# Finer-grained start-up of the first weight strip: split loads, per-slice handoff between engines, and a reordered opening schedule

A Trainium2 kernel in raw Bass, reviewed for correctness before it was run.

## The reference

~~~python
import jax
import jax.numpy as jnp
from jax import lax
import numpy as np
D_MODEL = 1024
BATCH = 1
SEQ = 512
DEPTH = 2
PLE_DIM = 256
HEAD_DIM = 64
CHUNK = 128
A_HEADS = 4
A_WIDTH = A_HEADS * HEAD_DIM
B_HEADS = 6
B_WIDTH = B_HEADS * HEAD_DIM
RET_THETA = 10000.0
C_HEADS = 6
C_KV_HEADS = 2
C_GROUP = C_HEADS // C_KV_HEADS
C_WIDTH = C_HEADS * HEAD_DIM
C_KV_WIDTH = C_KV_HEADS * HEAD_DIM
WINDOW = 128
ROPE_THETA = 500000.0
ROPE_DIM = HEAD_DIM // 4
MIX_WIDTH = A_WIDTH + B_WIDTH + C_WIDTH
IN_SIZES = (A_WIDTH, A_WIDTH, B_WIDTH, B_WIDTH, B_WIDTH, B_WIDTH, C_WIDTH, C_KV_WIDTH, C_KV_WIDTH)
IN_WIDTH = 2 * A_WIDTH + 4 * B_WIDTH + C_WIDTH + 2 * C_KV_WIDTH
D_FF = ((8 * D_MODEL + 3 * 256 - 1) // (3 * 256)) * 256
EPS = 1e-6
NEG_INF = -1e30
kernel_name = 'hymba_style_gmlp_retention_swa_hybrid'
def rms_norm(x, w):
    xf = x.astype(jnp.float32)
    y = xf * lax.rsqrt(jnp.mean(xf * xf, axis=-1, keepdims=True) + EPS)
    return (y * w.astype(jnp.float32)).astype(x.dtype)
def head_norm(x):
    xf = x.astype(jnp.float32)
    mu = jnp.mean(xf, axis=-1, keepdims=True)
    var = jnp.mean(jnp.square(xf - mu), axis=-1, keepdims=True)
    return (xf - mu) * lax.rsqrt(var + EPS)
def rope(x, rot_dim, theta):
    s = x.shape[1]
    half = rot_dim // 2
    inv = 1.0 / (theta ** (jnp.arange(half, dtype=jnp.float32) / half))
    ang = jnp.arange(s, dtype=jnp.float32)[:, None] * inv[None, :]
    cos = jnp.cos(ang)[None, :, None, :]
    sin = jnp.sin(ang)[None, :, None, :]
    xr = x[..., :rot_dim].astype(jnp.float32)
    x1, x2 = xr[..., :half], xr[..., half:]
    rot = jnp.concatenate([x1 * cos - x2 * sin, x2 * cos + x1 * sin], axis=-1).astype(x.dtype)
    return jnp.concatenate([rot, x[..., rot_dim:]], axis=-1)
def split_cols(t, sizes):
    out, start = [], 0
    for s in sizes:
        out.append(t[..., start:start + s])
        start += s
    return out
def gmlp_mixer(u, v, ln_w, ln_b, w_s, b_s):
    b, s, _ = u.shape
    nc = s // CHUNK
    u = jax.nn.gelu(u)
    v = jax.nn.gelu(v)
    vn = head_norm(v.reshape(b, s, A_HEADS, HEAD_DIM)).reshape(b, s, A_WIDTH)
    vn = (vn * ln_w.astype(jnp.float32) + ln_b.astype(jnp.float32)).astype(v.dtype)
    vc = vn.reshape(b, nc, CHUNK, A_HEADS, HEAD_DIM)
    causal = jnp.tril(jnp.ones((CHUNK, CHUNK), dtype=bool))
    ws = jnp.where(causal[None], w_s, 0.0)
    mixed = jnp.einsum('hts,bcshd->bcthd', ws, vc) + b_s.T[None, None, :, :, None]
    return u * mixed.reshape(b, s, A_WIDTH)
def retention_mixer(q, k, v, g, gn_w):
    b, s, _ = q.shape
    nc = s // CHUNK
    f32 = jnp.float32
    q = rope(q.reshape(b, s, B_HEADS, HEAD_DIM), HEAD_DIM, RET_THETA).astype(f32)
    k = rope(k.reshape(b, s, B_HEADS, HEAD_DIM), HEAD_DIM, RET_THETA).astype(f32) * (HEAD_DIM ** -0.5)
    v = v.reshape(b, s, B_HEADS, HEAD_DIM).astype(f32)
    gamma = 1.0 - 2.0 ** (-5.0 - jnp.arange(B_HEADS, dtype=f32))
    log_g = jnp.log(gamma)
    idx = jnp.arange(CHUNK, dtype=f32)
    diff = idx[:, None] - idx[None, :]
    d_intra = jnp.where(diff[None] >= 0,
                        jnp.exp(jnp.maximum(diff, 0.0)[None] * log_g[:, None, None]), 0.0)
    d_to_end = jnp.exp((CHUNK - 1 - idx)[:, None] * log_g[None, :])
    d_from_start = jnp.exp((idx + 1.0)[:, None] * log_g[None, :])
    d_chunk = jnp.exp(CHUNK * log_g)
    qc = q.reshape(b, nc, CHUNK, B_HEADS, HEAD_DIM)
    kc = k.reshape(b, nc, CHUNK, B_HEADS, HEAD_DIM)
    vc = v.reshape(b, nc, CHUNK, B_HEADS, HEAD_DIM)
    sc = jnp.einsum('bcthd,bcshd->bchts', qc, kc) * d_intra[None, None]
    o_intra = jnp.einsum('bchts,bcshe->bcthe', sc, vc)
    kv = jnp.einsum('bcshd,sh,bcshe->bchde', kc, d_to_end, vc)
    def step(state, kv_c):
        return state * d_chunk[None, :, None, None] + kv_c, state
    init = jnp.zeros((b, B_HEADS, HEAD_DIM, HEAD_DIM), f32)
    _, prev = lax.scan(step, init, jnp.moveaxis(kv, 1, 0))
    prev = jnp.moveaxis(prev, 0, 1)
    o_cross = jnp.einsum('bcthd,bchde->bcthe', qc, prev) * d_from_start[None, None, :, :, None]
    o = (o_intra + o_cross).reshape(b, s, B_HEADS, HEAD_DIM)
    o = head_norm(o).reshape(b, s, B_WIDTH) * gn_w.astype(f32)
    return (jax.nn.silu(g.astype(f32)) * o).astype(g.dtype)
def swa_sink_mixer(q, k, v, sinks):
    b, s, _ = q.shape
    nc = s // CHUNK
    q = rope(q.reshape(b, s, C_HEADS, HEAD_DIM), ROPE_DIM, ROPE_THETA)
    k = rope(k.reshape(b, s, C_KV_HEADS, HEAD_DIM), ROPE_DIM, ROPE_THETA)
    v = v.reshape(b, s, C_KV_HEADS, HEAD_DIM)
    qb = q.reshape(b, nc, CHUNK, C_KV_HEADS, C_GROUP, HEAD_DIM)
    def banded(t):
        tb = t.reshape(b, nc, CHUNK, C_KV_HEADS, HEAD_DIM)
        prev = jnp.pad(tb[:, :-1], ((0, 0), (1, 0), (0, 0), (0, 0), (0, 0)))
        return jnp.concatenate([prev, tb], axis=2)
    kb, vb = banded(k), banded(v)
    sc = jnp.einsum('bcqhgd,bckhd->bchgqk', qb, kb).astype(jnp.float32) * (HEAD_DIM ** -0.5)
    qpos = jnp.arange(CHUNK)[:, None] + CHUNK
    kpos = jnp.arange(2 * CHUNK)[None, :]
    rel = qpos - kpos
    in_window = (rel >= 0) & (rel < WINDOW)
    first_pad = (jnp.arange(nc)[:, None, None] == 0) & (kpos < CHUNK)[None]
    mask = in_window[None] & ~first_pad
    sc = jnp.where(mask[None, :, None, None], sc, NEG_INF)
    sink = jnp.broadcast_to(sinks.astype(jnp.float32).reshape(1, 1, C_KV_HEADS, C_GROUP, 1, 1),
                            sc.shape[:-1] + (1,))
    probs = jax.nn.softmax(jnp.concatenate([sc, sink], axis=-1), axis=-1)[..., :-1]
    o = jnp.einsum('bchgqk,bckhd->bcqhgd', probs.astype(vb.dtype), vb)
    return o.reshape(b, s, C_WIDTH)
def setup_inputs(seed: int = 0) -> dict:
    key = jax.random.key(seed)
    ks = jax.random.split(key, 19)
    f32 = jnp.float32
    def nrm(k, shape, scale):
        return jax.random.normal(k, shape, f32) * scale
    def gain(k, shape):
        return 1.0 + 0.1 * jax.random.normal(k, shape, f32)
    return {
        'x': nrm(ks[0], (BATCH, SEQ, D_MODEL), 1.0),
        'p': nrm(ks[1], (DEPTH, BATCH, SEQ, PLE_DIM), 1.0),
        'norm_mix_pre': gain(ks[2], (DEPTH, D_MODEL)),
        'w_in': nrm(ks[3], (DEPTH, D_MODEL, IN_WIDTH), D_MODEL ** -0.5),
        'gmlp_ln_w': gain(ks[4], (DEPTH, A_WIDTH)),
        'gmlp_ln_b': nrm(ks[5], (DEPTH, A_WIDTH), 0.02),
        'gmlp_ws': nrm(ks[6], (DEPTH, A_HEADS, CHUNK, CHUNK), CHUNK ** -0.5),
        'gmlp_bs': 1.0 + nrm(ks[7], (DEPTH, A_HEADS, CHUNK), 0.1),
        'ret_gn_w': gain(ks[8], (DEPTH, B_WIDTH)),
        'attn_sinks': nrm(ks[9], (DEPTH, C_HEADS), 0.5),
        'w_out': nrm(ks[10], (DEPTH, MIX_WIDTH, D_MODEL), MIX_WIDTH ** -0.5),
        'norm_mix_post': gain(ks[11], (DEPTH, D_MODEL)),
        'norm_ffn_pre': gain(ks[12], (DEPTH, D_MODEL)),
        'w_ffn_in': nrm(ks[13], (DEPTH, D_MODEL, 2 * D_FF), D_MODEL ** -0.5),
        'w_ffn_out': nrm(ks[14], (DEPTH, D_FF, D_MODEL), D_FF ** -0.5),
        'norm_ffn_post': gain(ks[15], (DEPTH, D_MODEL)),
        'w_ple_gate': nrm(ks[16], (DEPTH, D_MODEL, D_MODEL), D_MODEL ** -0.5),
        'w_ple_proj': nrm(ks[17], (DEPTH, PLE_DIM, D_MODEL), PLE_DIM ** -0.5),
        'ple_norm': gain(ks[18], (DEPTH, D_MODEL)),
    }
def reference(x, p, norm_mix_pre, w_in, gmlp_ln_w, gmlp_ln_b, gmlp_ws, gmlp_bs, ret_gn_w,
              attn_sinks, w_out, norm_mix_post, norm_ffn_pre, w_ffn_in, w_ffn_out,
              norm_ffn_post, w_ple_gate, w_ple_proj, ple_norm):
    for i in range(DEPTH):
        h = rms_norm(x, norm_mix_pre[i])
        proj = h @ w_in[i]
        a_u, a_v, b_q, b_k, b_v, b_g, c_q, c_k, c_v = split_cols(proj, IN_SIZES)
        y_a = gmlp_mixer(a_u, a_v, gmlp_ln_w[i], gmlp_ln_b[i], gmlp_ws[i], gmlp_bs[i])
        y_b = retention_mixer(b_q, b_k, b_v, b_g, ret_gn_w[i])
        y_c = swa_sink_mixer(c_q, c_k, c_v, attn_sinks[i])
        mix = jnp.concatenate([y_a, y_b, y_c], axis=-1) @ w_out[i]
        x = x + rms_norm(mix, norm_mix_post[i])
        h = rms_norm(x, norm_ffn_pre[i])
        gate, up = split_cols(h @ w_ffn_in[i], (D_FF, D_FF))
        f = (jax.nn.silu(gate) * up) @ w_ffn_out[i]
        x = x + rms_norm(f, norm_ffn_post[i])
        ple = rms_norm(p[i] @ w_ple_proj[i], ple_norm[i])
        x = x + jax.nn.sigmoid(x @ w_ple_gate[i]) * ple
    return x
_drawn_inputs = setup_inputs
def setup_inputs(seed=0):
    import zlib
    import numpy as np
    out = dict(_drawn_inputs(seed))
    spreads = {}
    factors = {'gmlp_ln_b': 6.022, 'attn_sinks': 3.251}
    for name, (base, spread) in spreads.items():
        noise = np.random.default_rng([zlib.crc32(name.encode()), seed]).standard_normal(out[name].shape)
        drawn = base * np.exp(spread * noise) if base else spread * noise
        out[name] = jnp.asarray(drawn.astype(out[name].dtype))
    for name, factor in factors.items():
        out[name] = (out[name] * factor).astype(out[name].dtype)
    return out
~~~

## The kernel before

This version passed the check below.

Parts that the change does not touch are left out, as marked.

~~~python
import numpy as np
import concourse.bass as bass
from concourse import mybir
F32 = mybir.dt.float32
F32R = mybir.dt.float32r
BF16 = mybir.dt.bfloat16
I32 = mybir.dt.int32
ALU = mybir.AluOpType
ACT = mybir.ActivationFunctionType
AX = mybir.AxisListType
P = 128
D = 1024
S = 512
TILES = S // P
KD = D // P
HD = 64
A_HEADS = 4
B_HEADS = 6
C_HEADS = 6
BW = B_HEADS * HD
AW = A_HEADS * HD
FF = 2816
FCH = FF // P
PLE = 256
EPS = 1e-6
NEG = -1e30
SLOTS = 3
RAWS = 3
PIECE = 1024
GROUPS = {
# ... lines 31 to 38 left out
GNAMES = list(GROUPS)
# ... lines 40 to 50 left out
STRIPS = plan_strips()
NS = len(STRIPS)
SIDX = {s: i for i, s in enumerate(STRIPS)}
# ... lines 54 to 71 left out
def plan_schedule(depth):
# ... lines 73 to 79 left out
    def mm(strip, m, lay=None):
        add("mm", strip, m, lay=lay)
    def close(strip):
        add("conv", SIDX[strip] + SLOTS)
    def tail(pair, renew, after):
        lay = layer + (after == "mix")
        for m in range(TILES):
            mm(pair[0], m)
            if m >= 1:
                add(*renew, m - 1)
            if m >= 2 and after != "mix":
                add("T", after, m - 2, lay=lay)
            if m >= 1 and after == "ffn":
                add("pre", after, m - 1, lay=lay)
            if m == TILES - 1:
                close(pair[0])
            mm(pair[1], m)
            if m >= 1 and after == "mix" and lay < depth:
                add("T", after, m - 1, lay=lay)
                if m < TILES - 1:
                    add("pre", after, m - 1, lay=lay)
    for m, stage in ((0, "T"), (0, "conv"), (1, "T"), (0, "pre")):
        add("conv", 0) if stage == "conv" else add(stage, "mix", m)
    for layer in range(depth):
        if layer == 0:
            mm(ins[0], 0)
            add("T", "mix", 2)
            add("conv", 1)
            add("pre", "mix", 1)
            mm(ins[0], 1)
            add("T", "mix", 3)
            add("conv", 2)
            add("pre", "mix", 2)
            mm(ins[0], 2)
            add("pre", "mix", 3)
            mm(ins[1], 0)
            mm(ins[1], 1)
            mm(ins[0], 3)
            close(ins[0])
        at = plan_mixers()
        u = 4
        for s in ins[1:]:
            for m in range(TILES):
                if u >= 6:
                    mm(s, m)
                for e in at.pop(u, ()):
                    add(*e)
                u += 1
            close(s)
        mm(o[0], 0)
        for e in at.pop(52):
            add(*e)
# ... lines 132 to 144 left out
        close(o[1])
        tail(o[2:], ("post", "mix"), "ffn")
        add("post", "mix", 3)
        close(o[3])
        mm(f[0], 0)
        add("T", "ffn", 2)
        add("pre", "ffn", 3)
        mm(f[1], 0)
        add("T", "ffn", 3)
# ... lines 154 to 180 left out
        for s in g[:2]:
            for m in range(TILES):
                mm(s, m)
            close(s)
        tail(g[2:], ("gated",), "mix")
        nxt = layer + 1
        if nxt < depth:
# ... lines 188 to 190 left out
            mm(ins[0], 1, nxt)
            add("T", "mix", 3, lay=nxt)
            add("pre", "mix", 2, lay=nxt)
            add("pre", "mix", 3, lay=nxt)
            mm(ins[0], 2, nxt)
            mm(ins[1], 0, nxt)
            mm(ins[1], 1, nxt)
            mm(ins[0], 3, nxt)
            add("conv", SIDX[ins[0]] + SLOTS, lay=nxt)
        else:
            add("gated", 3)
    return ev
ACT_EVAC = ["ckv", "cq", "bv", "a", "bg"]
DVE_EVAC = ["bk", "bq"]
POSTS = ["mix", "ffn", "ple"]
TSTAGES = ["mix", "ffn", "gate"]
# ... lines 207 to 224 left out
TABLE_COLS = {}
# ... lines 226 to 230 left out
TABLE_W = _at
def build_trunk(nc, depth, x_in, p_t, pre_mix, w_in, ln_w, ln_b, ws_t, bs_t, gn_w, sinks, w_out,
                post_mix, pre_ffn, w_ffn_in, w_ffn_out, post_ffn, w_gate, w_ple, ple_norm,
                table, later, out):
    KB = 1024
    BASE = (nc.sbuf_base + 31) // 32 * 32
# ... lines 237 to 242 left out
    mid_lo = place("mid_lo", [P, FCH, S], F32R, 92)
    raw = [place(f"raw{i}", [P, PIECE], F32, 136 + 4 * i) for i in range(RAWS)]
    w_hi = [place(f"w_hi{i}", [P, 2 * PIECE], F32R, 148 + 8 * i) for i in range(SLOTS)]
    w_lo = [place(f"w_lo{i}", [P, 2 * PIECE], F32R, 172 + 8 * i) for i in range(SLOTS)]
# ... lines 247 to 324 left out
    gvar = small(4)
    gvt = small(4)
    gr = [small(4) for _ in range(2)]
    banks = [nc.alloc_psum_tensor(f"bank{i}", [P, 512], F32) for i in range(8)]
    sems = {}
    def sem(name):
        sems[name] = nc.alloc_semaphore(name)
        return sems[name]
    x_loaded = [sem(f"x_loaded{m}") for m in range(TILES)]
    raw_loaded = [sem(f"raw_loaded{i}") for i in range(RAWS)]
    table_loaded = sem("table_loaded")
    ident_loaded = sem("ident_loaded")
    consts_loaded = sem("consts_loaded")
    params_loaded = sem("params_loaded")
    ws_loaded = sem("ws_loaded")
    post_w_loaded = sem("post_w_loaded")
    pre_w_loaded = sem("pre_w_loaded")
    mix_col_loaded = sem("mix_col_loaded")
    ple_w_loaded = sem("ple_w_loaded")
    p_loaded = sem("p_loaded")
    stored = sem("stored")
    hi_ready = sem("hi_ready")
    lo_ready = sem("lo_ready")
    mm_done = sem("mm_done")
    x_T = sem("x_T")
    h_hi_ready = sem("h_hi_ready")
    h_lo_ready = sem("h_lo_ready")
    post_sq = sem("post_sq")
    post_r = sem("post_r")
    x_new = sem("x_new")
    ple_ready = sem("ple_ready")
    pre_sq = sem("pre_sq")
    pre_r = sem("pre_r")
    xn_ready = sem("xn_ready")
    evac_act = sem("evac_act")
    evac_dve = sem("evac_dve")
    ck_roped = sem("ck_roped")
    cq_roped = sem("cq_roped")
    b_roped = sem("b_roped")
    v_summed = sem("v_summed")
    v_ready = sem("v_ready")
    state_zero = sem("state_zero")
    swa_T = sem("swa_T")
# ... lines 368 to 414 left out
    schedule = plan_schedule(depth)
    order_mm = {(layer, *e[1:]): i for i, (layer, e) in enumerate(
        [entry for entry in schedule if entry[1][0] == "mm"])}
    last_use = {layer * NS + SIDX[strip]: i for (layer, strip, _), i in order_mm.items()}
# ... lines 419 to 449 left out
        if gname in ACT_EVAC:
            return evac_act, layer * 4 * len(ACT_EVAC) + 4 * ACT_EVAC.index(gname) + m + 1
        return evac_dve, layer * 4 * len(DVE_EVAC) + 4 * DVE_EVAC.index(gname) + m + 1
    def pieces(g):
        layer, (kind, name, i) = g // NS, STRIPS[g % NS]
        def view(w, k0, kn, c0, cn):
            return w[layer, k0 * P:(k0 + kn) * P, c0:c0 + cn].rearrange("(k p) c -> p k c", p=P)
        if kind == "in":
            c0, width = GROUPS[name]
            kn = KD // (1 if width == 256 else 2)
            return [view(w_in, i * kn + j * kn // 2, kn // 2, c0, width) for j in range(2)]
        if kind == "ffn":
            return [view(w_ffn_in, 0, KD, j * FF + i * P, P) for j in range(2)]
        w = {"out": w_out, "fo": w_ffn_out, "gate": w_gate, "ple": w_ple}[kind]
        return [view(w, 2 * i + j, 1, 0, D) for j in range(2)]
    def piece_size(g):
        kind, name, _ = STRIPS[g % NS]
        return GROUPS[name][1] * (4 if GROUPS[name][1] == 256 else 2) if kind == "in" else PIECE
    QUARTERS = [slice(q * D // 4, (q + 1) * D // 4) for q in range(4)]
    def ends(layer, m):
        return layer == depth - 1 and m == TILES - 1
    def in_parts(g, j):
        kind, name, i = STRIPS[g % NS]
        n = piece_size(g)
        if kind == "out" and 2 <= 2 * i + j < 5:
            return [(slice(0, n), gn_col[:, 2 * i + j - 2:2 * i + j - 1])]
        if kind != "in":
            return [(slice(0, n), None)]
        width = GROUPS[name][1]
        kn = n // width
        k0 = (i * 2 + j) * kn
        return [(slice(k * width, (k + 1) * width), mix_col[:, k0 + k:k0 + k + 1]) for k in range(kn)]
    def swa_bank(c, g):
        return banks[4 + 2 * (c % 2) + g]
    def ret_y_bank(c):
        return banks[7] if c < TILES - 1 else banks[5]
    with nc.Block() as block:
        @block.sync
        def _(sp):
            def load_x(m):
                sp.dma_start(x[:, m, :], x_in[m * P:(m + 1) * P, :]).then_inc(x_loaded[m], 16)
            sp.dma_start(tab[:, 0:P], table[:, 0:P]).then_inc(ident_loaded, 16)
            load_x(0)
            sp.dma_start(mix_col[:], pre_mix[0]).then_inc(mix_col_loaded, 16)
            for g in range(depth * NS):
                layer, s = divmod(g, NS)
                if s == 3:
                    if layer:
                        sp.wait_ge(mm_done, used_count((layer - 1) * NS + SIDX[("gate", None, 0)]))
                        sp.wait_ge(x_new, x_count(layer - 1, "ffn", 3))
                    sp.dma_start(wsT[:], ws_t[layer]).then_inc(ws_loaded, 16)
                    sp.dma_start(bs, bs_t[layer]).then_inc(params_loaded, 16)
                    sp.dma_start(snk, sinks[layer:layer + 1, :].partition_broadcast(P)).then_inc(params_loaded, 16)
                    sp.dma_start(gn_col[:], gn_w[layer]).then_inc(params_loaded, 16)
                    sp.dma_start(lnw[:], ln_w[layer:layer + 1, :].partition_broadcast(P)).then_inc(params_loaded, 16)
                    sp.dma_start(lnb[:], ln_b[layer:layer + 1, :].partition_broadcast(P)).then_inc(params_loaded, 16)
                if s == SIDX[("ffn", None, 0)]:
                    sp.wait_ge(ret_o, (layer + 1) * TILES)
                    sp.dma_start(post_w[:], post_mix[layer:layer + 1, :].partition_broadcast(P)).then_inc(post_w_loaded, 16)
                    sp.dma_start(pre_w[:], pre_ffn[layer:layer + 1, :].partition_broadcast(P)).then_inc(pre_w_loaded, 16)
                if s == SIDX[("ffn", None, 6)]:
                    sp.wait_ge(x_new, x_count(layer, "mix", 3))
                    sp.dma_start(post_w[:], post_ffn[layer:layer + 1, :].partition_broadcast(P)).then_inc(post_w_loaded, 16)
                if s == SIDX[("ple", None, 0)]:
                    sp.wait_ge(mm_done, used_count(layer * NS + SIDX[("fo", None, 5)]))
                    sp.dma_start(ple_w[:], ple_norm[layer:layer + 1, :].partition_broadcast(P)).then_inc(ple_w_loaded, 16)
                    if layer + 1 < depth:
                        sp.dma_start(mix_col[:], pre_mix[layer + 1]).then_inc(mix_col_loaded, 16)
                    sp.dma_start(p_raw[:], p_t[layer].rearrange("(k p) t -> p k t", p=P)).then_inc(p_loaded, 16)
                n = piece_size(g)
                for j, view in enumerate(pieces(g)):
                    q = 2 * g + j
                    if q >= RAWS:
                        sp.wait_ge(lo_ready, q - RAWS + 1)
                    dst = raw[q % RAWS][:, 0:n].rearrange("p (k c) -> p k c", k=view.shape[1])
                    sp.dma_start(dst, view).then_inc(raw_loaded[q % RAWS], 16)
                    if q == 1:
                        load_x(1)
                    if q == 2:
                        load_x(2)
                        sp.dma_start(tab[:, P:TABLE_W], table[:, P:TABLE_W]).then_inc(table_loaded, 16)
                        load_x(3)
                        sp.dma_start(later_m[:], later).then_inc(consts_loaded, 16)
            for m in range(TILES - 1):
                sp.wait_ge(x_new, x_count(depth - 1, "gate", m))
                sp.dma_start(out[m * P:(m + 1) * P, :], x[:, m, :]).then_inc(stored, 16)
            for q, cols in enumerate(QUARTERS):
                sp.wait_ge(last_x, q + 1)
                sp.dma_start(out[S - P:S, cols], x[:, TILES - 1, cols]).then_inc(stored, 16)
            sp.wait_ge(stored, 16 * (TILES - 1 + len(QUARTERS)))
        @block.tensor
        def _(pe):
            def mm3(out_ap, a_hi, a_lo, b_hi, b_lo, start, stop):
                pe.matmul(out_ap, a_hi, b_hi, start=start, stop=False, skip_group_check=True)
                pe.matmul(out_ap, a_hi, b_lo, start=False, stop=False, skip_group_check=True)
                return pe.matmul(out_ap, a_lo, b_hi, start=False, stop=stop, skip_group_check=True)
            def ts(m):
                return slice(m * P, (m + 1) * P)
            def mm_in(layer, g, strip, m):
                _, name, i = strip
                width = GROUPS[name][1]
                n = 1 if width == 256 else 2
                kn = KD // n
                if i == 0:
                    gi = GNAMES.index(name)
                    if gi:
                        pe.wait_ge(*evac(layer, GNAMES[gi - 1], m))
                    else:
                        pe.wait_ge(h_lo_ready, t_count(layer, "mix", m))
                hi = w_hi[g % SLOTS][:, 0:kn * width].rearrange("p (k c) -> p k c", k=kn)
                lo = w_lo[g % SLOTS][:, 0:kn * width].rearrange("p (k c) -> p k c", k=kn)
                for k in range(kn):
                    if k % (kn // 2) == 0:
                        pe.wait_ge(lo_ready, 2 * g + 1 + k // (kn // 2))
                    kk = i * kn + k
                    last = mm3(banks[m][:, 0:width], h_hi[:, kk, ts(m)], h_lo[:, kk, ts(m)],
                               hi[:, k, :], lo[:, k, :], kk == 0, kk == KD - 1)
                return last
            def mm_rows(a_hi, a_lo, k0, g, m, first, final):
                for k in range(2):
                    for half in range(2):
                        c = slice(k * D + half * 512, k * D + half * 512 + 512)
                        last = mm3(banks[2 * m + half][:, :], a_hi[:, k0 + k, ts(m)], a_lo[:, k0 + k, ts(m)],
                                   w_hi[g % SLOTS][:, c], w_lo[g % SLOTS][:, c],
                                   first and k == 0, final and k == 1)
                return last
            def mm_end(g):
                for half in range(2):
                    for k in range(2):
                        c = slice(k * D + half * 512, k * D + half * 512 + 512)
                        last = mm3(banks[2 * (TILES - 1) + half][:, :], h_hi[:, KD - 2 + k, ts(TILES - 1)],
                                   h_lo[:, KD - 2 + k, ts(TILES - 1)], w_hi[g % SLOTS][:, c], w_lo[g % SLOTS][:, c],
                                   False, k == 1)
                    if half == 0:
                        last.then_inc(last_half, 1)
                return last
            def mm_ffn(layer, g, strip, m):
                j = strip[2]
                cols = slice(0, S) if m is None else slice(m * S // 2, (m + 1) * S // 2)
                for part in range(2):
                    for k in range(KD):
                        c = slice(part * PIECE + k * P, part * PIECE + (k + 1) * P)
                        last = mm3(banks[2 * (j % 4) + part][:, cols], w_hi[g % SLOTS][:, c],
                                   w_lo[g % SLOTS][:, c], h_hi[:, k, cols], h_lo[:, k, cols],
                                   k == 0, k == KD - 1)
                return last
            def block_of(layer, strip, m):
                g = layer * NS + SIDX[strip]
                kind, _, i = strip
                if kind != "in":
                    pe.wait_ge(lo_ready, 2 * (g + 1))
                if kind == "in":
                    last = mm_in(layer, g, strip, m)
# ... lines 603 to 632 left out
                else:
                    if i == 0:
                        pe.wait_ge(ple_ready, layer * TILES + m + 1)
                    if i == 3 and ends(layer, m):
                        last = mm_end(g)
                    else:
                        last = mm_rows(h_hi, h_lo, 2 * i, g, m, i == 0, i == 3)
                last.then_inc(mm_done, 1)
            def transposes(layer, stage, m):
                src = x[:, m, :]
                if stage == "gate":
                    pe.wait_ge(x_new, x_count(layer, "ffn", m))
                elif stage == "mix" and layer == 0:
                    pe.wait_ge(x_loaded[m], 16)
                elif stage == "mix":
                    pe.wait_ge(x_new, x_count(layer - 1, "gate", m))
                else:
# ... lines 650 to 661 left out
            for layer, e in schedule:
# ... lines 663 to 725 left out
                elif kind == "ret_T":
# ... lines 727 to 731 left out
                    else:
                        pe.wait_ge(y_lo_ready, y_count(layer, ("swa_yT", 2)))
                    for i, src in enumerate((bk, bq)):
                        for j in range(3):
                            last = pe.transpose(banks[4 + i][:, j * P:(j + 1) * P],
# ... lines 737 to 747 left out
                elif kind == "ret_o":
# ... lines 749 to 753 left out
                    for j in range(3):
# ... lines 755 to 757 left out
                        for g in range(2):
                            cols = slice(j * P + g * HD, j * P + (g + 1) * HD)
                            last = pe.matmul(banks[4][:, cols], scm[:, g, j, :], bv[:, c, cols],
                                             start=(c == 0), stop=True, skip_group_check=True)
                    last.then_inc(ret_o, 1)
# ... lines 763 to 779 left out
                elif kind == "gmlp_mix":
# ... lines 781 to 783 left out
                    for hh in range(A_HEADS):
                        col = (hh % 2) * TILES * HD
                        last = pe.matmul(banks[6 + hh // 2][:, col:col + TILES * HD], wsT[:, hh, :],
                                         vn[:, :, hh * HD:(hh + 1) * HD], start=True, stop=True,
                                         skip_group_check=True)
                    last.then_inc(gm_mix, 1)
                elif kind == "gmlp_yT":
                    pe.wait_ge(gm_ya, layer + 1)
                    for k in range(2):
                        for c in range(TILES):
                            last = pe.transpose(banks[6 + k][:, c * P:(c + 1) * P],
                                                uv[:, c, k * P:(k + 1) * P], T_("ident"))
                        last.then_inc(y_T, 1)
        @block.scalar
        def _(act):
            def y_split(layer, e, bank, dst):
                n = y_count(layer, e)
                act.wait_ge(y_T, n)
                act.activation(dst, bank, ACT.Copy).then_inc(y_hi_ready, 1)
            def conv(g):
                if g >= depth * NS:
                    return
                n = piece_size(g)
                if g >= SLOTS:
                    act.wait_ge(mm_done, used_count(g - SLOTS))
                for j in range(2):
                    q = 2 * g + j
                    act.wait_ge(raw_loaded[q % RAWS], 16 * (q // RAWS + 1))
                    if j == 0 and g % NS == 0:
                        act.wait_ge(mix_col_loaded, 16 * (g // NS + 1))
                    if j == 0 and STRIPS[g % NS] == ("out", None, 2):
                        act.wait_ge(params_loaded, 16 * 5 * (g // NS + 1))
                    for cols, col in in_parts(g, j):
                        last = act.activation(w_hi[g % SLOTS][:, j * n + cols.start:j * n + cols.stop],
                                              raw[q % RAWS][:, cols], ACT.Copy,
                                              scale=1.0 if col is None else col)
                    last.then_inc(hi_ready, 1)
            squares = [0, 0]
            def after_squares():
                if squares[0]:
                    act.wait_ge(pre_sq, squares[0])
                if squares[1]:
                    act.wait_ge(post_sq, squares[1])
            def pre(layer, stage, m):
                n = pre_count(layer, stage, m)
                if layer == 0 and stage == "mix":
                    act.wait_ge(x_loaded[m], 16)
                elif stage == "mix":
                    act.wait_ge(x_new, x_count(layer - 1, "gate", m))
                else:
                    act.wait_ge(x_new, x_count(layer, "mix", m))
                if n > 2:
                    act.wait_ge(pre_r, n - 2)
                after_squares()
# ... lines 838 to 840 left out
            def split_T(layer, stage, m):
                for half in range(2):
                    dst = h_hi[:, 4 * half:4 * half + 4, m * P:(m + 1) * P]
                    act.wait_ge(x_T, t_count(layer, stage, m, half))
                    src = banks[2 * m + half][:, :].rearrange("p (k t) -> p k t", k=4)
                    act.activation(dst, src, ACT.Copy).then_inc(h_hi_ready, 1)
            for layer, e in schedule:
                kind = e[0]
                if kind == "conv":
                    conv(layer * NS + e[1])
                elif kind == "T":
                    split_T(layer, e[1], e[2])
                elif kind == "post":
                    _, stage, m = e
                    n = post_count(layer, stage, m)
                    strip = {"mix": ("out", None, 0), "ffn": ("fo", None, FCH // 2 - 1),
                             "ple": ("ple", None, 0)}[stage]
                    act.wait_ge(mm_done, mm_count(layer, strip, m))
# ... lines 859 to 864 left out
                    act.activation(junk[:, 512:D], banks[2 * m + 1][:, :], ACT.Square, scale=D ** -0.5,
                                   accum_out=ss_post[n % 2][:, 1:2]).then_inc(post_sq, 1)
                    if stage == "ffn" and m == 0:
                        act.wait_ge(p_loaded, 16 * (layer + 1))
                        act.activation(p_hi[:], p_raw[:], ACT.Copy).then_inc(p_hi_ready, 1)
                elif kind == "pre":
                    pre(layer, e[1], e[2])
                elif kind == "gated":
                    m = e[1]
# ... lines 874 to 877 left out
                    if ends(layer, m):
                        for q, cols in enumerate(QUARTERS):
                            if q == 0:
                                act.wait_ge(last_half, 1)
                            if q == 2:
                                act.wait_ge(mm_done, mm_count(layer, ("gate", None, 3), m))
                            act.activation(sig[:, cols], banks[2 * m + q // 2][:, (q % 2) * 256:(q % 2 + 1) * 256],
                                           ACT.Sigmoid).then_inc(last_sig, 1)
                        continue
# ... lines 887 to 915 left out
                elif kind == "swa_prev":
# ... lines 917 to 921 left out
                    act.activation(esink[c % 2], dsink[c % 2], ACT.Exp).then_inc(swa_exp, 1)
                elif kind == "swa_PT" and e[1]:
                    c = e[1]
                    act.wait_ge(swa_PT, layer * TILES + c + 1)
# ... lines 926 to 958 left out
                elif kind == "mm" and e[1][0] == "in":
# ... lines 960 to 964 left out
                    if name == "ckv":
                        act.wait_ge(pre_r, pre_count(layer, "mix", m))
                        act.activation(ck[:, m, :], banks[m][:, 0:P], ACT.Copy, scale=r_mix[m])
                        act.activation(cv[:, m, :, 0:HD], banks[m][:, P:2 * P].rearrange("p (g d) -> p g d", g=2),
# ... lines 969 to 985 left out
        def _(pool):
# ... lines 987 to 994 left out
            pool.wait_ge(pool_init, 3)
            def pre(layer, stage, m):
                n = pre_count(layer, stage, m)
                pool.wait_ge(pre_sq, n)
                if stage == "ffn" and xn_count(layer, m) > 2:
                    pool.wait_ge(xn_ready, xn_count(layer, m) - 2)
                if n > 1:
                    pool.wait_ge(pre_r, n - 1)
                step(pool.tensor_scalar(t_pre, ss_pre[n % 2], EPS, None, ALU.add))
                last = pool.tensor_tensor(r_mix[m] if stage == "mix" else r_pre[n % 2], t_pre, half_neg[:, 0:1],
                                          ALU.pow)
                last.then_inc(pre_r, 1)
                if stage == "mix":
                    h = slice(m * B_HEADS, (m + 1) * B_HEADS)
                    pool.wait_ge(pre_r, n)
# ... lines 1010 to 1013 left out
            for layer, e in schedule:
                kind = e[0]
                if kind == "post":
# ... lines 1017 to 1024 left out
                    pool.tensor_tensor(r_post[n % 2], t_post, half_neg[:, 0:1], ALU.pow).then_inc(post_r, 1)
                elif kind == "pre":
                    pre(layer, e[1], e[2])
                elif kind == "swa_cur" and e[1] == 0:
                    if layer:
                        pool.wait_ge(x_new, x_count(layer - 1, "ffn", 3))
                    pool.memset(state[:], 0.0).then_inc(state_zero, 1)
                    pool.wait_ge(ws_loaded, 16 * (layer + 1))
                    pool.affine_select(out=wsT[:], in_=wsT[:], compare_op=ALU.is_ge, fill=0.0, base=0,
                                       pattern=[[0, A_HEADS], [1, P]],
                                       channel_multiplier=-1).then_inc(ws_ready, 1)
                elif kind == "mm" and e[1] == group_final("bv"):
                    m = e[2]
                    pool.wait_ge(v_summed, layer * TILES + m + 1)
# ... lines 1039 to 1081 left out
                    pool.tensor_tensor(vn[:, m, :], vn[:, m, :], lnb[:], ALU.add).then_inc(gm_vn, 1)
        @block.vector
        def _(dve):
            counts = {}
            def done(ins, signal):
                counts[signal.name] = counts.get(signal.name, 0) + 1
                ins.then_inc(signal, 1)
                return signal, counts[signal.name]
            def landed(token):
                if token:
                    dve.wait_ge(*token)
            def step(ins):
                landed(done(ins, dve_step))
            def heads(ap, n):
                return ap.rearrange("p (h d) -> p h d", h=n)
            def conv(g):
                if g >= depth * NS:
                    return
                n = piece_size(g)
                for j in range(2):
                    q = 2 * g + j
                    dve.wait_ge(hi_ready, q + 1)
                    lo = w_lo[g % SLOTS][:, j * n:(j + 1) * n]
                    hi = w_hi[g % SLOTS][:, j * n:(j + 1) * n].bitcast(F32)
                    for cols, col in in_parts(g, j):
                        if col is None:
                            last = dve.tensor_tensor(lo, raw[q % RAWS][:, cols], hi, ALU.subtract)
                        else:
                            last = dve.scalar_tensor_tensor(out=lo[:, cols], in0=raw[q % RAWS][:, cols],
                                                            scalar=col, in1=hi[:, cols],
                                                            op0=ALU.mult, op1=ALU.subtract)
                    done(last, lo_ready)
            def pre(layer, m):
                n = pre_count(layer, "ffn", m)
                dve.wait_ge(pre_r, n)
                if xn_count(layer, m) > 2:
                    lay, r = divmod(xn_count(layer, m) - 3, TILES)
                    dve.wait_ge(x_T, t_count(lay, "ffn", r))
                dve.wait_ge(pre_w_loaded, 16 * (layer + 1))
                done(dve.scalar_tensor_tensor(out=xn[(xn_count(layer, m) - 1) % 2][:], in0=x[:, m, :],
                                              scalar=r_pre[n % 2], in1=pre_w[:], op0=ALU.mult, op1=ALU.mult), xn_ready)
            def rope_full(layer, which, m):
                dst = (bk, bq)[which]
                xr = banks[m][:, 0:BW].rearrange("p (h s d) -> p h s d", h=6, s=2)
                ar = rope_a[:].rearrange("p (h s d) -> p h s d", h=6, s=2)
                br = rope_b[:].rearrange("p (h s d) -> p h s d", h=6, s=2)
# ... lines 1128 to 1130 left out
                dve.tensor_tensor(ar, xr, cos, ALU.mult)
                landed(done(dve.tensor_tensor(br, xr, sin, ALU.mult), evac_dve))
                o = dst[:, m, :].rearrange("p (h s d) -> p h s d", h=6, s=2)
                dve.tensor_tensor(o[:, :, 0, :], ar[:, :, 0, :], br[:, :, 1, :], ALU.subtract)
                spent["rope"] = done(dve.tensor_tensor(o[:, :, 1, :], ar[:, :, 1, :], br[:, :, 0, :], ALU.add), b_roped)
            def rope_part(buf, n, m, signal):
                xr = heads(buf, n)[:, :, 0:16].rearrange("p h (s d) -> p h s d", s=2)
# ... lines 1138 to 1144 left out
                dve.tensor_tensor(xr[:, :, 0, :], ar[:, :, 0, :], br[:, :, 1, :], ALU.subtract)
                spent["rope"] = done(dve.tensor_tensor(xr[:, :, 1, :], ar[:, :, 1, :], br[:, :, 0, :], ALU.add), signal)
            def y_split(layer, e, bank, hi, lo):
                dve.wait_ge(y_hi_ready, y_count(layer, e))
                done(dve.tensor_tensor(lo, bank, hi.bitcast(F32), ALU.subtract), y_lo_ready)
            def mask3(ap):
                return ap[:, None, :].to_broadcast([P, 3, P])
            dve.wait_ge(pool_init, 3)
            spent = {}
            def split_T(layer, stage, m):
                for half in range(2):
# ... lines 1156 to 1158 left out
                    dve.wait_ge(h_hi_ready, t_count(layer, stage, m, half))
                    done(dve.tensor_tensor(lo, src, hi.bitcast(F32), ALU.subtract), h_lo_ready)
            for layer, e in schedule:
                kind = e[0]
                if kind == "conv":
                    conv(layer * NS + e[1])
                elif kind == "T":
                    split_T(layer, e[1], e[2])
                elif kind == "post":
# ... lines 1168 to 1171 left out
                    else:
                        dve.wait_ge(post_w_loaded, 16 * (2 * layer + (1 if stage == "mix" else 2)))
                    dve.wait_ge(post_r, n)
                    wrow = ple_w if stage == "ple" else post_w
                    if stage != "ple":
                        landed(spent.get("upd"))
                    for half in range(2):
                        c = slice(half * 512, half * 512 + 512)
                        dst = ple_n[:, m, c] if stage == "ple" else upd[:, c]
                        last = dve.scalar_tensor_tensor(out=dst, in0=banks[2 * m + half][:, :],
                                                        scalar=r_post[n % 2], in1=wrow[:, c],
                                                        op0=ALU.mult, op1=ALU.mult)
                    if stage == "ple":
                        done(last, ple_ready)
                    else:
                        step(last)
                        spent["upd"] = done(dve.tensor_tensor(x[:, m, :], x[:, m, :], upd[:], ALU.add), x_new)
                    if stage == "ffn" and m == 0:
                        dve.wait_ge(p_hi_ready, layer + 1)
                        done(dve.tensor_tensor(p_lo[:], p_raw[:], p_hi[:].bitcast(F32),
                                          ALU.subtract), p_lo_ready)
                elif kind == "pre":
                    if e[1] == "ffn":
                        pre(layer, e[2])
                elif kind == "gated":
                    m = e[1]
                    if ends(layer, m):
                        for q, cols in enumerate(QUARTERS):
                            dve.wait_ge(last_sig, q + 1)
                            step(dve.tensor_tensor(sig[:, cols], sig[:, cols], ple_n[:, m, cols], ALU.mult))
                            done(dve.tensor_tensor(x[:, m, cols], x[:, m, cols], sig[:, cols], ALU.add), last_x)
                        continue
                    dve.wait_ge(sig_ready, layer * TILES + m + 1)
                    dve.wait_ge(ple_ready, layer * TILES + m + 1)
                    step(dve.tensor_tensor(sig[:], sig[:], ple_n[:, m, :], ALU.mult))
                    done(dve.tensor_tensor(x[:, m, :], x[:, m, :], sig[:], ALU.add), x_new)
                elif kind == "mid":
                    j = e[1]
                    b = 2 * (j % 4) + 1
                    dve.wait_ge(silu_ready, layer * FCH + j + 1)
                    done(dve.tensor_tensor(banks[b][:, :], silu_g[:], banks[b][:, :], ALU.mult), prod_ready)
                    dve.wait_ge(mid_hi_ready, layer * FCH + j + 1)
                    done(dve.tensor_tensor(mid_lo[:, j, :], banks[b][:, :], mid_hi[:, j, :].bitcast(F32),
# ... lines 1215 to 1335 left out
_ORDER = ["x_in", "p_t", "pre_mix", "w_in", "ln_w", "ln_b", "ws_t", "bs_t", "gn_w", "sinks", "w_out",
          "post_mix", "pre_ffn", "w_ffn_in", "w_ffn_out", "post_ffn", "w_gate", "w_ple", "ple_norm",
          "table", "later"]
def kernel(x, p, norm_mix_pre, w_in, gmlp_ln_w, gmlp_ln_b, gmlp_ws, gmlp_bs, ret_gn_w, attn_sinks,
# ... lines 1340 to 1359 left out
    for name in _ORDER:
        a = np.ascontiguousarray(values[name])
        arrays[f"in_{name}"] = a
        args.append(nc.dram_tensor(f"in_{name}", a.shape, mybir.dt.from_np(a.dtype), kind="ExternalInput").ap())
    out = nc.dram_tensor("out", [S, D], F32, kind="ExternalOutput").ap()
# ... lines 1365 to 1368 left out
~~~

## The change

The change shortens the time before the first matmul. The two pieces of strip 0 are each loaded as two half DMAs, and the high/low split hands every 256-column slice onward by itself, the first three of each piece through `first_hi` and `first_lo`. The tensor engine can then begin with slice 0 while later slices are still being loaded or converted. The opening schedule also starts the first matmul block after only one tile's transposes and moves the other transposes behind it.

~~~diff
--- before.py
+++ after.py
@@ -97,17 +97,19 @@
             if m >= 1 and after == "mix" and lay < depth:
                 add("T", after, m - 1, lay=lay)
                 if m < TILES - 1:
                     add("pre", after, m - 1, lay=lay)
-    for m, stage in ((0, "T"), (0, "conv"), (1, "T"), (0, "pre")):
-        add("conv", 0) if stage == "conv" else add(stage, "mix", m)
+    add("T", "mix", 0)
+    add("conv", 0)
+    add("pre", "mix", 0)
     for layer in range(depth):
         if layer == 0:
             mm(ins[0], 0)
-            add("T", "mix", 2)
+            add("T", "mix", 1)
             add("conv", 1)
             add("pre", "mix", 1)
             mm(ins[0], 1)
+            add("T", "mix", 2)
             add("T", "mix", 3)
             add("conv", 2)
             add("pre", "mix", 2)
             mm(ins[0], 2)
@@ -342,8 +344,10 @@
     mix_col_loaded = sem("mix_col_loaded")
     ple_w_loaded = sem("ple_w_loaded")
     p_loaded = sem("p_loaded")
     stored = sem("stored")
+    first_hi = sem("first_hi")
+    first_lo = sem("first_lo")
     hi_ready = sem("hi_ready")
     lo_ready = sem("lo_ready")
     mm_done = sem("mm_done")
     x_T = sem("x_T")
@@ -467,8 +471,10 @@
         return GROUPS[name][1] * (4 if GROUPS[name][1] == 256 else 2) if kind == "in" else PIECE
     QUARTERS = [slice(q * D // 4, (q + 1) * D // 4) for q in range(4)]
     def ends(layer, m):
         return layer == depth - 1 and m == TILES - 1
+    def raw_count(q):
+        return 16 * (q // RAWS + 1 + (q % RAWS < 2))
     def in_parts(g, j):
         kind, name, i = STRIPS[g % NS]
         n = piece_size(g)
         if kind == "out" and 2 <= 2 * i + j < 5:
@@ -521,9 +527,13 @@
                     q = 2 * g + j
                     if q >= RAWS:
                         sp.wait_ge(lo_ready, q - RAWS + 1)
                     dst = raw[q % RAWS][:, 0:n].rearrange("p (k c) -> p k c", k=view.shape[1])
-                    sp.dma_start(dst, view).then_inc(raw_loaded[q % RAWS], 16)
+                    if q < 2:
+                        sp.dma_start(dst[:, 0:2, :], view[:, 0:2, :]).then_inc(raw_loaded[q], 16)
+                        sp.dma_start(dst[:, 2:4, :], view[:, 2:4, :]).then_inc(raw_loaded[q], 16)
+                    else:
+                        sp.dma_start(dst, view).then_inc(raw_loaded[q % RAWS], 16)
                     if q == 1:
                         load_x(1)
                     if q == 2:
                         load_x(2)
@@ -558,9 +568,13 @@
                         pe.wait_ge(h_lo_ready, t_count(layer, "mix", m))
                 hi = w_hi[g % SLOTS][:, 0:kn * width].rearrange("p (k c) -> p k c", k=kn)
                 lo = w_lo[g % SLOTS][:, 0:kn * width].rearrange("p (k c) -> p k c", k=kn)
                 for k in range(kn):
-                    if k % (kn // 2) == 0:
+                    if g == 0 and k % 4 < 3:
+                        pe.wait_ge(first_lo, k - k // 4 + 1)
+                    elif g == 0:
+                        pe.wait_ge(lo_ready, k // 4 + 1)
+                    elif k % (kn // 2) == 0:
                         pe.wait_ge(lo_ready, 2 * g + 1 + k // (kn // 2))
                     kk = i * kn + k
                     last = mm3(banks[m][:, 0:width], h_hi[:, kk, ts(m)], h_lo[:, kk, ts(m)],
                                hi[:, k, :], lo[:, k, :], kk == 0, kk == KD - 1)
@@ -807,14 +821,18 @@
                 if g >= SLOTS:
                     act.wait_ge(mm_done, used_count(g - SLOTS))
                 for j in range(2):
                     q = 2 * g + j
-                    act.wait_ge(raw_loaded[q % RAWS], 16 * (q // RAWS + 1))
+                    act.wait_ge(raw_loaded[q % RAWS], raw_count(q) - (16 if q < 2 else 0))
                     if j == 0 and g % NS == 0:
                         act.wait_ge(mix_col_loaded, 16 * (g // NS + 1))
                     if j == 0 and STRIPS[g % NS] == ("out", None, 2):
                         act.wait_ge(params_loaded, 16 * 5 * (g // NS + 1))
-                    for cols, col in in_parts(g, j):
+                    for i, (cols, col) in enumerate(in_parts(g, j)):
+                        if q < 2 and i:
+                            last.then_inc(first_hi, 1)
+                        if q < 2 and i == 2:
+                            act.wait_ge(raw_loaded[q], raw_count(q))
                         last = act.activation(w_hi[g % SLOTS][:, j * n + cols.start:j * n + cols.stop],
                                               raw[q % RAWS][:, cols], ACT.Copy,
                                               scale=1.0 if col is None else col)
                     last.then_inc(hi_ready, 1)
@@ -1099,12 +1117,19 @@
                     return
                 n = piece_size(g)
                 for j in range(2):
                     q = 2 * g + j
-                    dve.wait_ge(hi_ready, q + 1)
+                    if q >= 2:
+                        dve.wait_ge(hi_ready, q + 1)
                     lo = w_lo[g % SLOTS][:, j * n:(j + 1) * n]
                     hi = w_hi[g % SLOTS][:, j * n:(j + 1) * n].bitcast(F32)
-                    for cols, col in in_parts(g, j):
+                    for i, (cols, col) in enumerate(in_parts(g, j)):
+                        if q < 2 and i:
+                            done(last, first_lo)
+                        if q < 2 and i < 3:
+                            dve.wait_ge(first_hi, 3 * j + i + 1)
+                        elif q < 2:
+                            dve.wait_ge(hi_ready, q + 1)
                         if col is None:
                             last = dve.tensor_tensor(lo, raw[q % RAWS][:, cols], hi, ALU.subtract)
                         else:
                             last = dve.scalar_tensor_tensor(out=lo[:, cols], in0=raw[q % RAWS][:, cols],
~~~

## The check

The check is the build for the chip, then a run in the instruction-level simulator with its race detector on. The run must end, and the outputs must be finite and agree with the reference within bounds. The ways it can end:

A. it passes
B. a data race: two accesses to the same memory (SBUF, PSUM or DRAM) that nothing orders, a PSUM bank conflict among them
C. a semaphore race: a wait that different increments can meet, or an increment or clear that is not ordered with a wait and can change what the wait sees
D. deadlock or hang: instructions wait on each other for ever, whether the build finds the cycle, the simulator stops, or the run times out
E. NaN or inf turns up in an output or on the way
F. wrong values: finite, but they differ from the reference by more than the check allows
G. a read of memory that was never written or still holds another tile's data, or an access out of bounds
H. the build refuses the kernel: no space, an operand or instruction that the hardware rules do not allow, or a check of the builder such as low-precision accumulation
I. the chip stops the program with an error

## The review, before the run

The main risk is the load of strip 0, so it comes first.

**raw_loaded[0] and raw_loaded[1].** For `q < 2` the sync engine issues two DMAs back to back. One fills `dst[:, 0:2, :]` and the other fills `dst[:, 2:4, :]`, and both end in `.then_inc(raw_loaded[q], 16)`. Nothing waits between them.

ScalarE then runs `act.wait_ge(raw_loaded[q % RAWS], raw_count(q) - (16 if q < 2 else 0))`. With `raw_count(0) = 16*(0+1+1) = 32`, that is a wait for 16 while both DMAs may be in flight.

A count of 16 does not identify the first half. The Trainium skill's DMA page says a DMA's 16 is made of separate completions from its engines, and that DMAs on one queue do not complete in order. Nine increments from the first half and seven from the second also reach 16, as do all sixteen from the second. ScalarE would then read `raw[q][:, 0:512]`, and VectorE would read it after `first_hi`, with part of the first half still missing.

The later wait for 32 at `i == 2` is sound, because it is the full total, but parts 0 and 1 have been read by then.

The old code shows no such wait in the visible lines:
- `x_loaded` has one semaphore per tile.
- `params_loaded` is waited only at `16 * 5 * (...)`, the total.
- `stored` is waited at its total.
- Later `raw_loaded` reloads are held behind `lo_ready`, so only one is outstanding.
- The second `post_w` load waits on `x_new`.

Passing before therefore says nothing in favour of this pattern.

**Later raw counts.** q=2 gives 16, q=3 gives 48 (32+16), q=4 gives 48 and q=5 gives 32. These match the DMAs issued.

**first_hi.** ScalarE attaches it to parts 0, 1 and 2 of each piece, giving 1 to 3 and then 4 to 6. `hi_ready` goes on part 3. VectorE waits for `3*j+i+1`, which is 1, 2, 3 and 4, 5, 6, then for `hi_ready` 1 and 2. These match, and one engine raises each in order.

**first_lo.** VectorE raises it three times per piece. TensorE waits for `k - k//4 + 1`, which is 1, 2, 3 for k=0..2 and 4, 5, 6 for k=4..6. It waits for `lo_ready` 1 at k=3 and 2 at k=7. These match. Waiting on VectorE's low slice also covers ScalarE's high slice.

**Shapes.** The constants need a first strip of width 256 with eight K blocks, so four per piece and 1024 columns. The `GROUPS` table is not shown, but `ckv` is 256 wide and leads `ACT_EVAC`, so this fits. `in_parts` then gives four parts, and the slices 0:2 and 2:4 cover the piece.

**Slices of w_hi and w_lo.** Writers and readers work on separate 256-column ranges, each behind its own count. `mix_col` is waited on before part 0, and VectorE inherits that order.

**Reordered schedule.**
- Transposes still run 0, 1, 2, 3, so `t_count` order holds.
- Block m=0 writes bank 0 and waits for tile 0's `h_lo_ready`. Tile 1's transposes use banks 2 and 3, and tiles 2 and 3 use banks 4 to 7.
- Blocks 1, 2 and 3 reuse banks 1, 2 and 3 only after the tile waits that free them.

**Deadlock.** ScalarE reaches the evacuation of block 0 after conv 0 and pre 0. TensorE needs only tile 0 and strip 0 for that block. Tile 1's x load is issued after q=1 with no wait in front. q=3 waits for `lo_ready` 1, which conv 0 supplies. No cycle was found.

**Numerics.** The arithmetic and accumulation order within a bank are unchanged. No NaN arises if the loads have landed.

The place that deserves the least trust is the wait for 16 on a semaphore that two outstanding DMAs raise. The race detector should report it as a wait that different increments can meet. It could instead be reported as a data race on `raw`, or be let through if DMAs on one queue are treated as ordered.

A 15%, B 8%, C 71%, D 2%, E 1%, F 1%, G 1%, H 1%, I 0%

Forecast: C

## The result

The version failed with a semaphore race.

~~~text
SemaphoreRace: Activation (I-7857) waits for semaphore $104 raw_loaded0 >= 16, which can be met by SP (I-121) (incremented it to 16) and also by SP (I-122) (incremented it to 32): on hardware the wait may pass after either.
~~~

## The repair

A later version passed the same check. Against the failing version:

~~~diff
--- before.py
+++ after.py
@@ -339,18 +339,19 @@
     consts_loaded = sem("consts_loaded")
     params_loaded = sem("params_loaded")
     ws_loaded = sem("ws_loaded")
     post_w_loaded = sem("post_w_loaded")
     pre_w_loaded = sem("pre_w_loaded")
     mix_col_loaded = sem("mix_col_loaded")
     ple_w_loaded = sem("ple_w_loaded")
     p_loaded = sem("p_loaded")
     stored = sem("stored")
+    first_raw = [sem(f"first_raw{i}") for i in range(2)]
     first_hi = sem("first_hi")
     first_lo = sem("first_lo")
     hi_ready = sem("hi_ready")
     lo_ready = sem("lo_ready")
     mm_done = sem("mm_done")
     x_T = sem("x_T")
     h_hi_ready = sem("h_hi_ready")
     h_lo_ready = sem("h_lo_ready")
     post_sq = sem("post_sq")
@@ -466,20 +467,18 @@
             return [view(w_ffn_in, 0, KD, j * FF + i * P, P) for j in range(2)]
         w = {"out": w_out, "fo": w_ffn_out, "gate": w_gate, "ple": w_ple}[kind]
         return [view(w, 2 * i + j, 1, 0, D) for j in range(2)]
     def piece_size(g):
         kind, name, _ = STRIPS[g % NS]
         return GROUPS[name][1] * (4 if GROUPS[name][1] == 256 else 2) if kind == "in" else PIECE
     QUARTERS = [slice(q * D // 4, (q + 1) * D // 4) for q in range(4)]
     def ends(layer, m):
         return layer == depth - 1 and m == TILES - 1
-    def raw_count(q):
-        return 16 * (q // RAWS + 1 + (q % RAWS < 2))
     def in_parts(g, j):
         kind, name, i = STRIPS[g % NS]
         n = piece_size(g)
         if kind == "out" and 2 <= 2 * i + j < 5:
             return [(slice(0, n), gn_col[:, 2 * i + j - 2:2 * i + j - 1])]
         if kind != "in":
             return [(slice(0, n), None)]
         width = GROUPS[name][1]
         kn = n // width
@@ -523,19 +522,19 @@
                         sp.dma_start(mix_col[:], pre_mix[layer + 1]).then_inc(mix_col_loaded, 16)
                     sp.dma_start(p_raw[:], p_t[layer].rearrange("(k p) t -> p k t", p=P)).then_inc(p_loaded, 16)
                 n = piece_size(g)
                 for j, view in enumerate(pieces(g)):
                     q = 2 * g + j
                     if q >= RAWS:
                         sp.wait_ge(lo_ready, q - RAWS + 1)
                     dst = raw[q % RAWS][:, 0:n].rearrange("p (k c) -> p k c", k=view.shape[1])
                     if q < 2:
-                        sp.dma_start(dst[:, 0:2, :], view[:, 0:2, :]).then_inc(raw_loaded[q], 16)
+                        sp.dma_start(dst[:, 0:2, :], view[:, 0:2, :]).then_inc(first_raw[q], 16)
                         sp.dma_start(dst[:, 2:4, :], view[:, 2:4, :]).then_inc(raw_loaded[q], 16)
                     else:
                         sp.dma_start(dst, view).then_inc(raw_loaded[q % RAWS], 16)
                     if q == 1:
                         load_x(1)
                     if q == 2:
                         load_x(2)
                         sp.dma_start(tab[:, P:TABLE_W], table[:, P:TABLE_W]).then_inc(table_loaded, 16)
                         load_x(3)
@@ -816,28 +815,31 @@
                 act.activation(dst, bank, ACT.Copy).then_inc(y_hi_ready, 1)
             def conv(g):
                 if g >= depth * NS:
                     return
                 n = piece_size(g)
                 if g >= SLOTS:
                     act.wait_ge(mm_done, used_count(g - SLOTS))
                 for j in range(2):
                     q = 2 * g + j
-                    act.wait_ge(raw_loaded[q % RAWS], raw_count(q) - (16 if q < 2 else 0))
+                    if q < 2:
+                        act.wait_ge(first_raw[q], 16)
+                    else:
+                        act.wait_ge(raw_loaded[q % RAWS], 16 * (q // RAWS + 1))
                     if j == 0 and g % NS == 0:
                         act.wait_ge(mix_col_loaded, 16 * (g // NS + 1))
                     if j == 0 and STRIPS[g % NS] == ("out", None, 2):
                         act.wait_ge(params_loaded, 16 * 5 * (g // NS + 1))
                     for i, (cols, col) in enumerate(in_parts(g, j)):
                         if q < 2 and i:
                             last.then_inc(first_hi, 1)
                         if q < 2 and i == 2:
-                            act.wait_ge(raw_loaded[q], raw_count(q))
+                            act.wait_ge(raw_loaded[q], 16)
                         last = act.activation(w_hi[g % SLOTS][:, j * n + cols.start:j * n + cols.stop],
                                               raw[q % RAWS][:, cols], ACT.Copy,
                                               scale=1.0 if col is None else col)
                     last.then_inc(hi_ready, 1)
             squares = [0, 0]
             def after_squares():
                 if squares[0]:
                     act.wait_ge(pre_sq, squares[0])
                 if squares[1]:
~~~

## Which parts matter

Each of these was run through the same check:

- only the part of the repair at lines 348 to 348 (from `first_hi = sem("first_hi")`) of the failing version: failed with a semaphore race, as before
- only the part of the repair at lines 834 to 834 (from `act.wait_ge(raw_loaded[q], raw_count(q))`) of the failing version: failed with a semaphore race, as before
- the repair without its part at lines 475 to 476 (from `def raw_count(q):`) of the failing version: passed the check
- the repair without its part at lines 532 to 532 (from `sp.dma_start(dst[:, 0:2, :], view[:, 0:2, :]).then_inc(raw_loaded[q], `) of the failing version: deadlocked ("DeadlockException: Deadlock detected! / simulate(): machine quiescent with 50 timeline(s) still parked — deadlock: /   core 0 I-132: parked on SemWait { wait: SyncWait { sync_type: semaphore, id: 123, ant_name: Some("lo_ready"), wait_mode: sem_ge_imm, wait_value: Some(1), wait_reg: None }, receive_overhead_ns: 0 }")

## Why

The fault is one semaphore raised by two DMAs that are in flight together, with a wait for half of their total. For `q < 2` the sync engine issues these lines back to back, with no wait between them:

- `sp.dma_start(dst[:, 0:2, :], view[:, 0:2, :]).then_inc(raw_loaded[q], 16)`
- `sp.dma_start(dst[:, 2:4, :], view[:, 2:4, :]).then_inc(raw_loaded[q], 16)`

ScalarE's `conv` then runs `act.wait_ge(raw_loaded[q % RAWS], raw_count(q) - (16 if q < 2 else 0))`. For q=0, `raw_count(0)` is 16*(0+1+1) = 32, so the wait is for 16. It is meant to say that the first half has landed, but either DMA can bring the count to 16.

The tool says exactly this. The wait on `raw_loaded0 >= 16` can be met by I-121, which took the count to 16, and also by I-122, which took it to 32. The first two increments of `raw_loaded[0]` in the sync engine's order are the two half loads of q=0. The pattern for q=1 on `raw_loaded[1]` is the same, but the run printed one report, for `raw_loaded0`.

The repair gives the first half its own semaphore. `first_raw` is declared, the first half's DMA raises `first_raw[q]`, and ScalarE waits `act.wait_ge(first_raw[q], 16)` before part 0. The second half alone raises `raw_loaded[q]`, and ScalarE waits for 16 there before part 2. Each wait is now for the full count of a single DMA.

Because each `raw_loaded` again gets 16 per use, the later wait goes back to `16 * (q // RAWS + 1)`. The q=3 load into `raw_loaded[0]` waits for `lo_ready` 1. VectorE gives that after piece 0's last part, which follows ScalarE's wait on the second half. So the two raises of `raw_loaded[0]` are never in flight together. This cures the fault; it does not merely silence the check.

The runs of parts agree:

- The declaration alone changes no DMA and no wait, and the race stayed.
- The changed wait before part 2 alone leaves the first wait of 16 on the shared semaphore, and the race stayed.
- Keeping `raw_count` in the repair passed, because nothing calls it any more. Its removal is tidying.
- Leaving the first half's DMA on `raw_loaded[q]` deadlocked, because nothing then raises `first_raw`.

In that last run the sync engine issues the loads of q=0, 1 and 2, then stops at `sp.wait_ge(lo_ready, q - RAWS + 1)`, which is 1 for q=3. ScalarE is at the start of piece 0 in `conv(0)`, waiting for `first_raw[0]`, and so never raises `first_hi`. VectorE waits for `first_hi` 1 and so never reaches `lo_ready`. The sync engine thus waits on VectorE, VectorE on ScalarE, and ScalarE on a semaphore with no writer. The printed wait for `lo_ready` 1 fits the sync engine's wait, though the message does not name the engine.

The finer `first_hi` and `first_lo` handoff and the reordered opening schedule are unchanged by the repair and passed with it, so they are not part of the fault.

Not settled: whether the failing run would also have shown a data race on `raw` had it continued, and whether the restored wait values are needed one by one. Those subsets were not run.

## On a chip

It could do harm on a chip: ScalarE and VectorE could convert slices 0 and 1 of a piece while part of the first half had not landed, giving wrong weights without an error. This rests on the Trainium skill's page "DMA: Bandwidth & Descriptors", which says that two in-flight DMAs sharing a semaphore can satisfy such a wait early and reports stale data seen that way on trn2. This kernel was not run on a chip.

## The review in hindsight

The review was right in letter and cause. The step that decided it was to ask which increments can make up the count: `raw_count(0) = 32`, the wait is for 16, both half loads may be in flight, and so "A count of 16 does not identify the first half." It then compared several visible older waits, found each either at its full total or on a semaphore with one load outstanding, and so did not take the earlier pass as cover for the new pattern.

It also separated the sound wait for 32 from the unsound wait for 16. Its checks of `first_hi`, `first_lo`, the later raw counts and the schedule hold: the repair leaves the handoff and the schedule as they were and passes, while the later raw counts, which the repair replaces, agree with the DMAs in the code. No real flaw shows against the runs.

## What to carry to other kernels

When one DMA is split so that work can start on its first half, give each half its own semaphore. A wait below the total of all DMAs in flight on a semaphore does not say which of them has landed. For each wait on a DMA semaphore, list the increments that can be outstanding at that moment, and check whether the count can be reached before the DMA it stands for has given its full 16. When an increment moves to a new semaphore, move its wait and correct the later counts together: here a wait whose increment was left behind deadlocked.
